# Reordered start-up of the input projections: one-piece first load, unscaled key/value evacuation scaled later, and a new timetable for table loads, query/key rotation and attention steps

A Trainium2 kernel in Tile, reviewed for correctness before it was run.

## The reference

~~~python
import math
import jax, jax.numpy as jnp
from jax import lax
import numpy as np
D_MODEL = 2048
BATCH = 1
SEQ = 256
DEPTH = 1
MIX_WIDTH = D_MODEL
HEAD_DIM = 128
ATTN_WIDTH = MIX_WIDTH // 2
ATTN_HEADS = ATTN_WIDTH // HEAD_DIM
KV_HEADS = 2
GQA_GROUP = ATTN_HEADS // KV_HEADS
WINDOW = 128
ATTN_BLOCK = 128
ROPE_THETA = 10000.0
GLA_WIDTH = MIX_WIDTH - ATTN_WIDTH
GLA_HEADS = 4
GLA_KEY_WIDTH = GLA_WIDTH // 2
GLA_DK = GLA_KEY_WIDTH // GLA_HEADS
GLA_DV = GLA_WIDTH // GLA_HEADS
GLA_DECAY_RANK = 16
GLA_GATE_NORMALIZER = 16.0
GLA_CHUNK = 64
D_FF = 5632
CONV_WIDTH = 3
NORM_EPS = 1e-6
IN_WIDTHS = (ATTN_WIDTH,
             KV_HEADS * HEAD_DIM,
             KV_HEADS * HEAD_DIM,
             GLA_KEY_WIDTH,
             GLA_KEY_WIDTH,
             GLA_WIDTH,
             GLA_WIDTH,
             GLA_DECAY_RANK,
             GLA_DECAY_RANK)
IN_TOTAL = sum(IN_WIDTHS)
kernel_name = "hymba_style_swa_gla_convffn_encoder"
def rms_norm(x, g):
    xf = x.astype(jnp.float32)
    y = xf * lax.rsqrt(jnp.mean(xf * xf, axis=-1, keepdims=True) + NORM_EPS)
    return (y * g.astype(jnp.float32)).astype(x.dtype)
def rope(x, pos):
    half = x.shape[-1] // 2
    inv = 1.0 / (ROPE_THETA ** (jnp.arange(half, dtype=jnp.float32) / half))
    ang = pos.astype(jnp.float32)[:, None] * inv[None, :]
    cos = jnp.cos(ang)[:, None, :]
    sin = jnp.sin(ang)[:, None, :]
    xf = x.astype(jnp.float32)
    x1, x2 = xf[..., :half], xf[..., half:]
    return jnp.concatenate([x1 * cos - x2 * sin, x2 * cos + x1 * sin], axis=-1).astype(x.dtype)
def window_attention(q, k, v, sink):
    B, T, HQ, D = q.shape
    nb = T // ATTN_BLOCK
    qb = q.reshape(B, nb, ATTN_BLOCK, KV_HEADS, GQA_GROUP, D)
    pad = ((0, 0), (ATTN_BLOCK, ATTN_BLOCK), (0, 0), (0, 0))
    kb = jnp.pad(k, pad).reshape(B, nb + 2, ATTN_BLOCK, KV_HEADS, D)
    vb = jnp.pad(v, pad).reshape(B, nb + 2, ATTN_BLOCK, KV_HEADS, D)
    kw = jnp.concatenate([kb[:, :-2], kb[:, 1:-1], kb[:, 2:]], axis=2)
    vw = jnp.concatenate([vb[:, :-2], vb[:, 1:-1], vb[:, 2:]], axis=2)
    s = jnp.einsum('bnqhgd,bnshd->bhgnqs', qb, kw).astype(jnp.float32) * (D ** -0.5)
    qi = jnp.arange(ATTN_BLOCK)[:, None]
    sj = jnp.arange(3 * ATTN_BLOCK)[None, :]
    rel = sj - ATTN_BLOCK - qi
    kpos = jnp.arange(nb)[:, None, None] * ATTN_BLOCK - ATTN_BLOCK + sj[None]
    mask = (jnp.abs(rel) <= WINDOW)[None] & (kpos >= 0) & (kpos < T)
    s = jnp.where(mask, s, -jnp.inf)
    sk = sink.astype(jnp.float32).reshape(KV_HEADS, GQA_GROUP)[None, :, :, None, None, None]
    m = jnp.maximum(jnp.max(s, axis=-1, keepdims=True), sk)
    p = jnp.exp(s - m)
    p = p / (jnp.sum(p, axis=-1, keepdims=True) + jnp.exp(sk - m))
    o = jnp.einsum('bhgnqs,bnshd->bnqhgd', p.astype(v.dtype), vw)
    return o.reshape(B, T, HQ * D)
def gla_chunked(q, k, v, g, strict):
    B, H, T, DK = q.shape
    DV = v.shape[-1]
    C = GLA_CHUNK
    n = T // C
    q = q.reshape(B, H, n, C, DK)
    k = k.reshape(B, H, n, C, DK)
    g = g.reshape(B, H, n, C, DK)
    v = v.reshape(B, H, n, C, DV)
    b = jnp.cumsum(g, axis=3)
    b_last = b[:, :, :, -1:, :]
    b_ref = b[:, :, :, C // 2:C // 2 + 1, :]
    a = jnp.einsum('bhnid,bhnjd->bhnij', q * jnp.exp(b - b_ref), k * jnp.exp(b_ref - b))
    mask = jnp.tril(jnp.ones((C, C), dtype=bool), -1 if strict else 0)
    a = jnp.where(mask, a, 0.0)
    o_intra = jnp.einsum('bhnij,bhnje->bhnie', a, v)
    q_in = q * jnp.exp(b)
    k_out = k * jnp.exp(b_last - b)
    chunk_decay = jnp.exp(b_last[:, :, :, 0, :])
    def step(state, inp):
        qc, kc, vc, dc = inp
        o = jnp.einsum('bhid,bhde->bhie', qc, state)
        state = state * dc[..., None] + jnp.einsum('bhjd,bhje->bhde', kc, vc)
        return state, o
    s0 = jnp.zeros((B, H, DK, DV), jnp.float32)
    xs = (jnp.moveaxis(q_in, 2, 0), jnp.moveaxis(k_out, 2, 0),
          jnp.moveaxis(v, 2, 0), jnp.moveaxis(chunk_decay, 2, 0))
    _, o_inter = lax.scan(step, s0, xs)
    o_inter = jnp.moveaxis(o_inter, 0, 2)
    return (o_intra + o_inter).reshape(B, H, T, DV)
def bidirectional_gla(q, k, v, lr_f, lr_b, wa2_f, ba_f, wa2_b, ba_b, gate, out_norm_g):
    B, T, _ = q.shape
    f32 = jnp.float32
    def heads(t, d):
        return jnp.transpose(t.astype(f32).reshape(B, T, GLA_HEADS, d), (0, 2, 1, 3))
    qh = heads(q, GLA_DK) * (GLA_DK ** -0.5)
    kh = heads(k, GLA_DK)
    vh = heads(v, GLA_DV)
    g_f = jax.nn.log_sigmoid((lr_f @ wa2_f + ba_f).astype(f32)) / GLA_GATE_NORMALIZER
    g_b = jax.nn.log_sigmoid((lr_b @ wa2_b + ba_b).astype(f32)) / GLA_GATE_NORMALIZER
    gf = heads(g_f, GLA_DK)
    gb = heads(g_b, GLA_DK)
    o_fwd = gla_chunked(qh, kh, vh, gf, strict=False)
    flip = lambda t: jnp.flip(t, axis=2)
    o_bwd = flip(gla_chunked(flip(qh), flip(kh), flip(vh), flip(gb), strict=True))
    o = jnp.transpose(o_fwd + o_bwd, (0, 2, 1, 3)).astype(v.dtype)
    o = rms_norm(o, out_norm_g)
    o = o * jax.nn.silu(gate.reshape(B, T, GLA_HEADS, GLA_DV))
    return o.reshape(B, T, GLA_WIDTH)
def conv_gated_ffn(h, w_up, conv_w, conv_b, w_down):
    u = h @ w_up
    up_ = jnp.pad(u, ((0, 0), (1, 1), (0, 0)))
    u = up_[:, :-2] * conv_w[0] + up_[:, 1:-1] * conv_w[1] + up_[:, 2:] * conv_w[2] + conv_b
    gate, val = jnp.split(u, 2, axis=-1)
    return (jax.nn.silu(gate) * val) @ w_down
def hybrid_layer(x, norm1_g, w_in, q_norm_g, k_norm_g, sink, wa2_f, ba_f, wa2_b, ba_b,
                 gla_out_norm_g, w_out, norm2_g, w_up, conv_w, conv_b, w_down):
    B, T, _ = x.shape
    pos = jnp.arange(T, dtype=jnp.int32)
    h = rms_norm(x, norm1_g)
    proj = h @ w_in
    offsets = []
    acc = 0
    for w in IN_WIDTHS[:-1]:
        acc += w
        offsets.append(acc)
    q_a, k_a, v_a, q_g, k_g, v_g, gate_g, lr_f, lr_b = jnp.split(proj, offsets, axis=-1)
    qa = rope(rms_norm(q_a.reshape(B, T, ATTN_HEADS, HEAD_DIM), q_norm_g), pos)
    ka = rope(rms_norm(k_a.reshape(B, T, KV_HEADS, HEAD_DIM), k_norm_g), pos)
    va = v_a.reshape(B, T, KV_HEADS, HEAD_DIM)
    o_attn = window_attention(qa, ka, va, sink)
    o_gla = bidirectional_gla(q_g, k_g, v_g, lr_f, lr_b, wa2_f, ba_f, wa2_b, ba_b,
                              gate_g, gla_out_norm_g)
    x = x + jnp.concatenate([o_attn, o_gla], axis=-1) @ w_out
    x = x + conv_gated_ffn(rms_norm(x, norm2_g), w_up, conv_w, conv_b, w_down)
    return x
def setup_inputs(seed: int = 0) -> dict:
    key = jax.random.key(seed)
    ks = jax.random.split(key, 20)
    f32 = jnp.float32
    L = DEPTH
    def nrm(k, shape, scale):
        return jax.random.normal(k, shape, f32) * scale
    return {
        "x": nrm(ks[0], (BATCH, SEQ, D_MODEL), 1.0),
        "norm1_g": 1.0 + nrm(ks[1], (L, D_MODEL), 0.02),
        "w_in": nrm(ks[2], (L, D_MODEL, IN_TOTAL), D_MODEL ** -0.5),
        "attn_q_norm_g": 1.0 + nrm(ks[3], (L, HEAD_DIM), 0.02),
        "attn_k_norm_g": 1.0 + nrm(ks[4], (L, HEAD_DIM), 0.02),
        "attn_sink": nrm(ks[5], (L, ATTN_HEADS), 0.5),
        "gla_wa2_fwd": nrm(ks[6], (L, GLA_DECAY_RANK, GLA_KEY_WIDTH), GLA_DECAY_RANK ** -0.5),
        "gla_ba_fwd": nrm(ks[7], (L, GLA_KEY_WIDTH), 0.1),
        "gla_wa2_bwd": nrm(ks[8], (L, GLA_DECAY_RANK, GLA_KEY_WIDTH), GLA_DECAY_RANK ** -0.5),
        "gla_ba_bwd": nrm(ks[9], (L, GLA_KEY_WIDTH), 0.1),
        "gla_out_norm_g": 1.0 + nrm(ks[10], (L, GLA_DV), 0.02),
        "w_out": nrm(ks[11], (L, MIX_WIDTH, D_MODEL), MIX_WIDTH ** -0.5),
        "norm2_g": 1.0 + nrm(ks[12], (L, D_MODEL), 0.02),
        "w_up": nrm(ks[13], (L, D_MODEL, 2 * D_FF), D_MODEL ** -0.5),
        "conv_w": nrm(ks[14], (L, CONV_WIDTH, 2 * D_FF), CONV_WIDTH ** -0.5),
        "conv_b": nrm(ks[15], (L, 2 * D_FF), 0.02),
        "w_down": nrm(ks[16], (L, D_FF, D_MODEL), D_FF ** -0.5),
    }
def reference(x, norm1_g, w_in, attn_q_norm_g, attn_k_norm_g, attn_sink, gla_wa2_fwd,
              gla_ba_fwd, gla_wa2_bwd, gla_ba_bwd, gla_out_norm_g, w_out, norm2_g,
              w_up, conv_w, conv_b, w_down):
    for l in range(DEPTH):
        x = hybrid_layer(x, norm1_g[l], w_in[l], attn_q_norm_g[l], attn_k_norm_g[l],
                         attn_sink[l], gla_wa2_fwd[l], gla_ba_fwd[l], gla_wa2_bwd[l],
                         gla_ba_bwd[l], gla_out_norm_g[l], w_out[l], norm2_g[l],
                         w_up[l], conv_w[l], conv_b[l], w_down[l])
    return x
_drawn_inputs = setup_inputs
def setup_inputs(seed=0):
    import zlib
    import numpy as np
    out = dict(_drawn_inputs(seed))
    spreads = {}
    factors = {'norm1_g': 3.018,
     'attn_q_norm_g': 8.0,
     'attn_k_norm_g': 8.0,
     'attn_sink': 8.0,
     'gla_ba_fwd': 4.279,
     'gla_ba_bwd': 4.352,
     'gla_out_norm_g': 6.323,
     'norm2_g': 4.137,
     'conv_b': 4.122}
    for name, (base, spread) in spreads.items():
        noise = np.random.default_rng([zlib.crc32(name.encode()), seed]).standard_normal(out[name].shape)
        drawn = base * np.exp(spread * noise) if base else spread * noise
        out[name] = __import__('jax').numpy.asarray(drawn.astype(out[name].dtype))
    for name, factor in factors.items():
        out[name] = (out[name] * factor).astype(out[name].dtype)
    return out
~~~

## The kernel before

This version passed the check below.

~~~python
from contextlib import ExitStack
import numpy as np
import concourse.bass as bass
import concourse.tile as tile
from concourse import mybir
from concourse._compat import with_exitstack
F32 = mybir.dt.float32
F32R = mybir.dt.float32r
BF16 = mybir.dt.bfloat16
U32 = mybir.dt.uint32
U16 = mybir.dt.uint16
AF = mybir.ActivationFunctionType
ALU = mybir.AluOpType
AX = mybir.AxisListType
PSUM = bass.MemoryType.PSUM
A = slice(None)
P = 128
T = 256
DM = 2048
NKT = DM // P
HEADS = 8
KVH = 2
GH = 4
DFF = 5632
NFF = DFF // P
EPS = 1e-6
WCOLS = 1024
IN_CHUNKS = [
    ("kv", [(1024, 512)], 512),
    ("qa0", [(0, 512)], 512),
    ("qa1", [(512, 512)], 512),
    ("lk0", [(4608, 32), (2048, 240)], 272),
    ("lk1", [(2288, 272)], 272),
    ("qg", [(1536, 512)], 512),
    ("vg0", [(2560, 512)], 512),
    ("vg1", [(3072, 512)], 512),
    ("gt0", [(3584, 512)], 512),
    ("gt1", [(4096, 512)], 512),
]
def in_units(ci):
    return [1] * 16 if ci == 0 else [3] * 5 + [1] if ci in (3, 4) else [2] * 8
C_COS, C_SIN, C_MASK, C_MF, C_MB = 0, 256, 512, 1024, 1280
C_QG, C_QGS, C_KG, C_KGS = 1536, 1664, 1792, 1920
NCST = 2048
R_ID, R_SINK, R_GN, R_G2, R_CW, R_CB, R_LO = 0, 128, 136, 392, 408, 672, 760
NPRM = 762
@with_exitstack
def tile_hymba_layer(
    ctx: ExitStack,
    tc: tile.TileContext,
    n1: bass.AP,
    xr: bass.AP,
    wi: bass.AP,
    wo: bass.AP,
    wu: bass.AP,
    wd: bass.AP,
    dec: bass.AP,
    cst: bass.AP,
    prm: bass.AP,
    wa: bass.AP,
    out: bass.AP,
):
    nc = tc.nc
    V, S, G, PE = nc.vector, nc.scalar, nc.gpsimd, nc.tensor
    pers = ctx.enter_context(tc.tile_pool(name="pers", bufs=1))
    ar = ctx.enter_context(tc.tile_pool(name="ar", bufs=17))
    wp = ctx.enter_context(tc.tile_pool(name="wp", bufs=3))
    wk = ctx.enter_context(tc.tile_pool(name="wk", bufs=2))
    sm = ctx.enter_context(tc.tile_pool(name="sm", bufs=2))
    pacc = ctx.enter_context(tc.tile_pool(name="pacc", bufs=4, space=PSUM))
    paux = ctx.enter_context(tc.tile_pool(name="paux", bufs=4, space=PSUM))
    def arena(shape, dt, name):
        return ar.tile(shape, dt, name=name, tag="ar")
    def work(shape, dt, name, tag="wk", bufs=None):
        return wk.tile(shape, dt, name=name, tag=tag, bufs=bufs or (4 if tag == "wk" else 2))
    def acc(name):
        return pacc.tile([P, 512], F32, name=name, tag="acc")
    def aux(name):
        return paux.tile([P, 512], F32, name=name, tag="aux")
    def raw(name):
        return wp.tile([P, WCOLS], F32, name=name, tag="raw", bufs=4)
    last = {}
    def weights(flat, first, cols, name):
        r = raw(f"r{name}")
        last["SP"] = nc.sync.dma_start(out=r[:, :cols], in_=flat[first : first + P * cols].rearrange("(p c) -> p c", p=P))
        hi = wp.tile([P, WCOLS], F32R, name=f"h{name}", tag="hi", bufs=4)
        lo = wp.tile([P, WCOLS], F32R, name=f"l{name}", tag="lo")
        with tc.high_priority(offset=1500):
            last["ACT"] = S.activation(hi[:, :cols], r[:, :cols], AF.Copy)
            last["DVE"] = V.tensor_tensor(lo[:, :cols], r[:, :cols], hi[:, :cols].bitcast(F32), ALU.subtract)
        return hi, lo
    def in_order(later, earlier):
        tc.add_manual_dep(
            later.ins, earlier.ins.name, mybir.DependencyInfo(mybir.DependencyClass.NoSync, mybir.DependencyReason.DATA),
            reason="order",
        )
    def after(engine, ins):
        in_order(ins, last[engine])
    def split(hi, lo, src):
        S.activation(hi, src, AF.Copy)
        V.tensor_tensor(lo, src, hi.bitcast(F32), ALU.subtract)
    def product(d, a, b, start=True, stop=True):
        PE.matmul(d, a[0], b[0], start=start, stop=False)
        PE.matmul(d, a[0], b[1], start=False, stop=False)
        PE.matmul(d, a[1], b[0], start=False, stop=stop)
    def both(tiles, *index):
        return [x[index] for x in tiles]
    g1 = pers.tile([P, NKT], F32, name="g1")
    nc.scalar.dma_start(out=g1, in_=n1)
    prm_sb = pers.tile([P, NPRM], F32, name="prm_sb")
    ident = prm_sb[:, R_ID : R_ID + P]
    sink = prm_sb[:, R_SINK : R_SINK + 8]
    gn = prm_sb[:, R_GN : R_GN + 256]
    g2 = prm_sb[:, R_G2 : R_G2 + 16]
    cw = prm_sb[:, R_CW : R_CW + 264].rearrange("p (j n) -> p j n", j=3)
    cb = prm_sb[:, R_CB : R_CB + 88]
    hh, hl = [], []
    for i in range(2):
        hh.append(arena([P, 8, T], F32R, f"hh{i}"))
        hl.append(arena([P, 8, T], F32R, f"hl{i}"))
    def first_weights(kt):
        r = raw(f"ri0{kt}")
        src = wi[kt * P * 768 : (kt + 1) * P * 768].rearrange("(p c) -> p c", p=P)
        for a, b in ((512, 768), (0, 512)) if kt == 0 else ((0, 768),):
            last["SP"] = nc.sync.dma_start(out=r[:, a:b], in_=src[:, a:b])
        hi = wp.tile([P, WCOLS], F32R, name=f"hi0{kt}", tag="hi", bufs=4)
        lo = wp.tile([P, WCOLS], F32R, name=f"li0{kt}", tag="lo")
        w, x, g = r[:, :512], r[:, 512:768], g1[:, kt : kt + 1]
        xh, xl = hh[kt // 8][:, kt % 8], hl[kt // 8][:, kt % 8]
        with tc.high_priority(offset=1500):
            first = S.activation(xh, x, AF.Copy, scale=g)
            last["ACT"] = S.activation(hi[:, :512], w, AF.Copy)
            in_order(last["ACT"], first)
            V.tensor_tensor(lo[:, :512], w, hi[:, :512].bitcast(F32), ALU.subtract)
            last["DVE"] = V.scalar_tensor_tensor(out=xl, in0=x, scalar=g, in1=xh.bitcast(F32), op0=ALU.mult, op1=ALU.subtract)
        return hi, lo
    ones = pers.tile([P, P], F32, name="ones")
    V.memset(ones, 1.0)
    mhalf = pers.tile([P, 32], F32, name="mhalf")
    V.memset(mhalf, -0.5)
    act0 = sm.tile([P, 1], F32, name="act0", tag="act0")
    S.activation(act0, ones[:, 0:1], AF.Exp)
    warm = aux("warm")
    for i in range(9):
        PE.matmul(warm[:, :P], ones, ones, start=True, stop=True)
    ssq1 = pers.tile([P, 2, 4], F32, name="ssq1")
    rstd1 = pers.tile([P, 2], F32, name="rstd1")
    def inv_sqrt(dst, src, mul, add, n):
        t = sm.tile([P, 32], F32, name="isq", tag="isq")
        V.tensor_scalar(t[:, :n], src, mul, add, op0=ALU.mult, op1=ALU.add)
        G.tensor_tensor(dst, t[:, :n], mhalf[:, :n], op=ALU.pow)
    xrows = []
    def load_rows(c):
        if c % 2 == 0:
            xrows.append(arena([P, 2, 1024], F32, f"xq{c}"))
        after("SP", nc.sync.dma_start(out=xrows[c // 2][:, c % 2], in_=xr[c]))
    def token_square(c):
        for t in range(2):
            junk = work([P, 512], BF16, "junkx")
            after("ACT", S.activation(
                junk, xrows[c // 2][:, c % 2, t * 512 : t * 512 + 512], AF.Square, accum_out=ssq1[:, t, c : c + 1]
            ))
    def token_norm():
        s1 = sm.tile([P, 2], F32, name="s1", tag="s1")
        V.tensor_reduce(s1, ssq1, AX.X, ALU.add)
        inv_sqrt(rstd1, s1, 1.0 / DM, EPS, 2)
    cst_sb = arena([P, NCST], F32, "cst_sb")
    dec_sb = arena([P, 4, 384], F32R, "dec_sb")
    wa_sb = arena([P, 1024], F32, "wa_sb")
    def load_consts():
        after("SP", nc.sync.dma_start(out=prm_sb, in_=prm))
    def load_tables(i):
        sl = slice(i * 1024, i * 1024 + 1024)
        after("SP", nc.sync.dma_start(out=cst_sb[:, sl], in_=cst[:, sl]))
    def load_decay(i):
        r = raw(f"dec{i}")
        nc.sync.dma_start(out=r[:, :768], in_=dec[i])
        V.tensor_copy(dec_sb[:, 2 * i : 2 * i + 2].rearrange("p a c -> p (a c)"), r[:, :768])
    def load_wa():
        nc.sync.dma_start(out=wa_sb, in_=wa)
    in_first = [0]
    hooks = {}
    def at(ci, u, fn, *args):
        hooks.setdefault((ci, u), []).append((fn, args))
    def run_hooks(ci, u):
        for fn, args in hooks.get((ci, u), ()):
            fn(*args)
    def project(ci):
        name, _, width = IN_CHUNKS[ci]
        ps = [acc(f"p{name}{t}")[:, :width] for t in range(2)]
        kt = 0
        for u, per in enumerate(in_units(ci)):
            run_hooks(ci, u)
            if ci == 0:
                hi, lo = first_weights(kt)
                in_first[0] += P * 768
            else:
                hi, lo = weights(wi, in_first[0], per * width, f"i{name}{u}")
                in_first[0] += P * per * width
            for k in range(per):
                a, o = kt // 8, kt % 8
                wh, wl = hi[:, k * width : (k + 1) * width], lo[:, k * width : (k + 1) * width]
                for t in range(2):
                    xh = hh[a][:, o, t * P : t * P + P]
                    xl = hl[a][:, o, t * P : t * P + P]
                    PE.matmul(ps[t], xh, wh, start=(kt == 0), stop=False)
                    PE.matmul(ps[t], xh, wl, start=False, stop=False)
                    PE.matmul(ps[t], xl, wh, start=False, stop=(kt == NKT - 1))
                kt += 1
        return ps
    def evac(dst, src, t, func=AF.Copy):
        with tc.high_priority(offset=1500):
            S.activation(dst, src, func, scale=rstd1[:, t : t + 1])
    rope_kg = arena([P, 2, 1024], F32, "rope_kg")
    rope = rope_kg[:, 0].rearrange("p (a b c d) -> p a b c d", a=2, b=2, c=2)
    kg_sb = rope_kg[:, 1].rearrange("p (t c) -> p t c", t=2)
    def rope_tables():
        for r, (a, b) in enumerate(((C_QG, C_QGS), (C_KG, C_KGS))):
            for t in range(2):
                for i, (c, g) in enumerate(((C_COS, a), (C_SIN, b))):
                    after("DVE", V.tensor_tensor(
                        rope[:, r, t, i], cst_sb[:, c + t * P : c + t * P + P], cst_sb[:, g : g + P], ALU.mult
                    ))
    def rotate(src, n, which, t, name):
        a = rope[:, which, t, 0].unsqueeze(1).broadcast_to([P, n, P])
        b = rope[:, which, t, 1].unsqueeze(1)
        r = work([P, 4, P], F32, f"ro{name}")
        s = work([P, 4, P], F32, f"rs{name}")
        V.tensor_tensor(r[:, :n], src, a, ALU.mult)
        V.tensor_tensor(s[:, :n, 0:64], src[:, :, 64:128], b[:, :, 0:64].broadcast_to([P, n, 64]), ALU.mult)
        V.tensor_tensor(s[:, :n, 64:128], src[:, :, 0:64], b[:, :, 64:128].broadcast_to([P, n, 64]), ALU.mult)
        V.tensor_tensor(r[:, :n], r[:, :n], s[:, :n], ALU.add)
        return r
    def head_ssq(src, n, dst, name):
        sq = work([P, 4, P], F32, f"sq{name}")
        V.tensor_tensor(sq[:, :n], src, src, ALU.mult)
        V.tensor_reduce(dst, sq[:, :n], AX.X, ALU.add)
    kv_gq = arena([P, 2, 2, 512], F32, "kv_gq")
    kv_sb, gq_sb = kv_gq[:, 0], kv_gq[:, 1]
    qa_sb = arena([P, 2, 2, 512], F32, "qa_sb")
    kvr = arena([P, 4, 2, T], F32R, "kvr")
    kT, vv = (kvr[:, 0], kvr[:, 1]), (kvr[:, 2], kvr[:, 3])
    qT = [arena([P, HEADS, T], F32R, f"qT{i}") for i in range(2)]
    rsq = pers.tile([P, 2, HEADS], F32, name="rsq")
    oah = arena([P, HEADS, T], F32R, "oah")
    oal = arena([P, HEADS, T], F32R, "oal")
    def keys():
        rot = []
        for t in range(2):
            k = kv_sb[:, t, 0:256].rearrange("p (h d) -> p h d", h=KVH)
            ss = sm.tile([P, KVH], F32, name="ssk", tag="ssk")
            rk = sm.tile([P, KVH], F32, name="rk", tag="rk")
            head_ssq(k, KVH, ss, f"k{t}")
            inv_sqrt(rk, ss, 1.0 / P, EPS, KVH)
            r = rotate(k, KVH, 1, t, f"k{t}")
            for h in range(KVH):
                V.tensor_scalar(r[:, h], r[:, h], rk[:, h : h + 1], None, op0=ALU.mult)
            rot.append(r)
        yield
        pt = aux("ptk")
        ptv = pt.rearrange("p (h s) -> p h s", h=KVH)
        for t in range(2):
            for h in range(KVH):
                PE.transpose(ptv[:, h, t * P : t * P + P], rot[t][:, h], ident)
        split(*kT, ptv)
        split(*vv, kv_sb[:, :, 256:512])
    def queries(g):
        rot = []
        for t in range(2):
            q = qa_sb[:, g, t].rearrange("p (h d) -> p h d", h=4)
            ss = sm.tile([P, 4], F32, name="ssq", tag="ssq")
            head_ssq(q, 4, ss, f"q{g}{t}")
            inv_sqrt(rsq[:, t, 4 * g : 4 * g + 4], ss, 1.0, P * EPS, 4)
            rot.append(rotate(q, 4, 0, t, f"q{g}{t}"))
        yield
        for t in range(2):
            pt = aux(f"ptq{g}{t}")
            for h in range(4):
                PE.transpose(pt[:, h * P : h * P + P], rot[t][:, h], ident)
            split(*both(qT, A, slice(4 * g, 4 * g + 4), slice(t * P, t * P + P)), pt.rearrange("p (h s) -> p h s", h=4))
    pair_ps = {}
    def attend(h):
        kv = h // 4
        pss = aux(f"pss{h}")
        sc = work([P, 2, T], F32, f"sc{h}", "sc", 3)
        m = sm.tile([P, 8], F32, name="m", tag="m", bufs=3)
        for t in range(2):
            product(pss[:, t * T : t * T + T], both(qT, A, h, slice(t * P, t * P + P)), both(kT, A, kv))
        for t in range(2):
            V.tensor_tensor_reduce(
                sc[:, t], pss[:, t * T : t * T + T], cst_sb[:, C_MASK + t * T : C_MASK + t * T + T],
                rsq[:, t, h : h + 1], sink[:, h : h + 1], ALU.add, ALU.max, m[:, t : t + 1],
            )
        V.tensor_scalar(m[:, 2:4], m[:, 0:2], -1.0, None, op0=ALU.mult)
        for t in range(2):
            S.activation(sc[:, t], sc[:, t], AF.Exp, bias=m[:, 2 + t : 3 + t], accum_out=m[:, 4 + t : 5 + t])
        S.activation(m[:, 6:8], m[:, 0:2], AF.Exp, bias=sink[:, h : h + 1], scale=-1.0)
        V.tensor_tensor(m[:, 4:6], m[:, 4:6], m[:, 6:8], ALU.add)
        V.reciprocal(m[:, 6:8], m[:, 4:6])
        for t in range(2):
            V.tensor_scalar(sc[:, t], sc[:, t], m[:, 6 + t : 7 + t], None, op0=ALU.mult)
        yield
        pp = aux(f"pp{h}")
        for t in range(2):
            for k in range(2):
                PE.transpose(pp[:, k * T + t * P : k * T + t * P + P], sc[:, t, k * P : k * P + P], ident)
        pT = work([P, 2, 2, T], F32R, f"pT{h}", "pT")
        split(pT[:, 0], pT[:, 1], pp.rearrange("p (k s) -> p k s", k=2))
        yield
        if h % 2 == 0:
            pair_ps[0] = aux(f"po{h}")
        po = pair_ps[0]
        for k in range(2):
            product(
                po[:, (h % 2) * T : (h % 2) * T + T], both(vv, A, k, slice(kv * P, kv * P + P)),
                (pT[:, 0, k], pT[:, 1, k]), start=(k == 0), stop=(k == 1),
            )
        if h % 2 == 1:
            split(oah[:, h - 1 : h + 1], oal[:, h - 1 : h + 1], po.rearrange("p (k s) -> p k s", k=2))
    lr_sb = pers.tile([P, 2, P], F32, name="lr_sb")
    V.memset(lr_sb[:, :, 96:P], 1.0)
    gkT = arena([P, 2, GH, T], F32, "gkT")
    gh = arena([P, 2, 1024], F32R, "gh")
    gl = arena([P, 2, 1024], F32R, "gl")
    vg = arena([P, 2, 1024], F32, "vg")
    ogh = arena([P, HEADS, T], F32R, "ogh")
    ogl = arena([P, HEADS, T], F32R, "ogl")
    sg = arena([P, 2, 1024], F32, "sg")
    atr = [arena([P, GH, 4, P], F32R, f"atr{i}") for i in range(2)]
    vgr = [arena([P, 2, 1024], F32R, f"vgr{i}") for i in range(2)]
    o_sb = arena([P, GH, 2, T], F32, "o_sb")
    def gates():
        pl = aux("pl")
        for t in range(2):
            PE.transpose(pl[:, t * P : t * P + P], lr_sb[:, t], ident)
        lrr = work([P, 2, T], F32R, "lrr")
        war = arena([P, 2, 1024], F32R, "war")
        for i, (x, src) in enumerate(((lrr, pl[:, :T]), (war, wa_sb))):
            S.activation(x[:, 0], src, AF.Copy)
            V.scalar_tensor_tensor(
                out=x[:, 1], in0=x[:, 0].bitcast(F32), scalar=prm_sb[:, R_LO + i : R_LO + i + 1], in1=src, op0=ALU.mult, op1=ALU.add
            )
        yield
        mn = arena([P, 4, 512], F32, "mn")
        na = arena([P, 4, 512], F32, "na")
        for t in range(2):
            for d in range(2):
                pz = aux(f"pz{t}{d}")
                PE.matmul(pz, lrr[:, 1, t * P : t * P + P], war[:, 1, d * 512 : d * 512 + 512], start=True, stop=True)
                m, n = mn[:, 2 * t + d], na[:, 2 * t + d]
                V.tensor_scalar(m, pz, 0.0, None, op0=ALU.min)
                V.scalar_tensor_tensor(out=n, in0=m, scalar=2.0, in1=pz, op0=ALU.mult, op1=ALU.subtract)
                S.activation(n, n, AF.Exp)
        S.activation(na, na, AF.Ln, bias=ones[:, 0:1])
        for t in range(2):
            m, n = mn[:, 2 * t : 2 * t + 2], na[:, 2 * t : 2 * t + 2]
            V.tensor_tensor(m, m, n, ALU.subtract)
            h = gh[:, t].rearrange("p (d c) -> p d c", d=2)
            S.activation(h, m, AF.Copy)
            V.tensor_tensor(gl[:, t].rearrange("p (d c) -> p d c", d=2), m, h.bitcast(F32), ALU.subtract)
    def gla_keys():
        yield
        for i in range(2):
            pk = aux(f"pk{i}")
            for j in range(2):
                for t in range(2):
                    hd = 2 * i + j
                    PE.transpose(pk[:, j * T + t * P : j * T + t * P + P], kg_sb[:, t, hd * P : hd * P + P], ident)
            S.activation(gkT[:, 0, 2 * i : 2 * i + 2].rearrange("p h s -> p (h s)"), pk, AF.Copy)
    def gla_queries():
        yield
        for t in range(2):
            q = gq_sb[:, t].rearrange("p (h d) -> p h d", h=GH)
            pq = aux(f"pgq{t}")
            for h in range(GH):
                PE.transpose(pq[:, h * P : h * P + P], q[:, h], ident)
            S.activation(
                gkT[:, 1, :, t * P : t * P + P], pq.rearrange("p (h s) -> p h s", h=GH), AF.Copy, scale=float(P) ** -0.5
            )
    PARTS = (
        (((0, 0, 128, 192, 1.0), (192, 1, 320, 192, 1.0), (256, 0, 0, 128, -1.0)),
         ((0, 0, 128, 64, 1.0), (64, 1, 192, 320, 1.0), (256, 0, 0, 128, -1.0))),
        (((0, 1, 128, 192, 1.0), (192, 0, 320, 192, 1.0), (256, 1, 0, 128, -1.0)),
         ((0, 1, 128, 64, 1.0), (64, 0, 192, 320, 1.0), (256, 1, 0, 128, -1.0))),
    )
    def scaled(h, t, es):
        for d in range(2):
            pe = aux(f"pe{h}{d}{t}")
            for j, src in enumerate((gh, gl)):
                PE.matmul(
                    pe[:, :384], src[:, t, d * 512 + h * P : d * 512 + h * P + P], dec_sb[:, 2 * d + t],
                    start=(j == 0), stop=(j == 1),
                )
            for at, role, to, n, sign in PARTS[d][t]:
                e = es[:, role, t].rearrange("p a s -> p (a s)")
                S.activation(e[:, to : to + n], pe[:, at : at + n], AF.Exp, scale=sign)
        for role in range(2):
            e = es[:, role, t]
            V.tensor_tensor(e, e, gkT[:, role, h, t * P : t * P + P].unsqueeze(1).broadcast_to([P, 4, P]), ALU.mult)
    def mix(h):
        es = arena([P, 2, 2, 4, P], F32, f"es{h}")
        scaled(h, 0, es)
        yield
        scaled(h, 1, es)
        yield
        def blk(role, t, what):
            return es[:, role, t, (0, 1 + t, 2 - t, 3)[what]]
        p1 = aux(f"p1{h}")
        p2 = aux(f"p2{h}")
        for s in range(2):
            for t in range(2):
                lv = 2 if s == t else 1
                PE.matmul(p1[:, (2 * s + t) * P : (2 * s + t + 1) * P], blk(0, s, lv), blk(1, t, lv), start=True, stop=True)
        for f in range(2):
            for t in range(2):
                PE.matmul(p2[:, (2 * f + t) * P : (2 * f + t + 1) * P], blk(0, t, 3 * f), blk(1, t, 3 - 3 * f), start=True, stop=True)
        at = work([P, 4, P], F32, f"at{h}", "sc", 3)
        S.activation(at.rearrange("p a s -> p (a s)"), p1, AF.Copy)
        diag = at[:, 0::3]
        for f, c in enumerate((C_MF, C_MB)):
            V.copy_predicated(
                diag, cst_sb[:, c : c + 256].bitcast(U32).rearrange("p (a s) -> p a s", a=2),
                p2[:, 2 * f * P : (2 * f + 2) * P].rearrange("p (a s) -> p a s", a=2),
            )
        split(atr[0][:, h], atr[1][:, h], at)
    def retrieve(h):
        po = aux(f"pog{h}")
        for t in range(2):
            for s in range(2):
                product(
                    po[:, t * T : t * T + T], both(atr, A, h, 2 * s + t), both(vgr, A, s, slice(h * T, h * T + T)),
                    start=(s == 0), stop=(s == 1),
                )
        o = o_sb[:, h]
        S.activation(o.rearrange("p t e -> p (t e)"), po, AF.Copy)
        ss = sm.tile([P, 2], F32, name="sso", tag="sso", bufs=4)
        rs = sm.tile([P, 2], F32, name="rso", tag="rso", bufs=4)
        for t in range(2):
            junk = work([P, T], BF16, "junko")
            S.activation(junk, o[:, t], AF.Square, accum_out=ss[:, t : t + 1])
        inv_sqrt(rs, ss, 1.0 / T, EPS, 2)
        yield
        for t in range(2):
            V.scalar_tensor_tensor(
                out=o[:, t], in0=o[:, t], scalar=rs[:, t : t + 1], in1=sg[:, t, h * T : h * T + T], op0=ALU.mult, op1=ALU.mult
            )
        yield
        pt = aux(f"pto{h}")
        for t in range(2):
            for e in range(2):
                PE.transpose(pt[:, e * T + t * P : e * T + t * P + P], o[:, t, e * P : e * P + P], ident)
        split(ogh[:, 2 * h : 2 * h + 2], ogl[:, 2 * h : 2 * h + 2], pt.rearrange("p (k s) -> p k s", k=2))
    def store(ci, ps):
        for t in range(2):
            if ci >= 8:
                c = ci - 8
                d = sg[:, t, c * 512 : c * 512 + 512]
                evac(d, ps[t], t, AF.Silu)
                dv = d.rearrange("p (h e) -> p h e", h=2)
                V.tensor_tensor(dv, dv, gn.unsqueeze(1).broadcast_to([P, 2, 256]), ALU.mult)
            elif ci == 3:
                evac(
                    lr_sb[:, t, 0:96].rearrange("p (a r) -> p a r", a=3), ps[t][:, 0:32].unsqueeze(1).broadcast_to([P, 3, 32]), t
                )
                evac(kg_sb[:, t, 0:240], ps[t][:, 32:272], t)
            else:
                evac(
                    (kv_sb[:, t], qa_sb[:, 0, t], qa_sb[:, 1, t], None, kg_sb[:, t, 240:512],
                     gq_sb[:, t], vg[:, t, 0:512], vg[:, t, 512:1024])[ci], ps[t], t,
                )
            if ci in (6, 7):
                sl = slice((ci - 6) * 512, (ci - 5) * 512)
                split(vgr[0][:, t, sl], vgr[1][:, t, sl], vg[:, t, sl])
    running = {}
    def go(*names):
        for name in names:
            if name not in running:
                fn = {"A": attend, "Q": queries, "M": mix, "R": retrieve}.get(name[0])
                running[name] = fn(int(name[1])) if fn else {"k": keys, "g": gates, "gk": gla_keys, "gq": gla_queries}[name]()
            next(running[name], None)
    for c, u in enumerate((6, 9, 12, 15)):
        at(0, u, load_rows, c)
    at(1, 2, load_tables, 0)
    at(1, 4, load_tables, 1)
    at(1, 6, load_consts)
    for c in range(4):
        at(1, c + 2, token_square, c)
    at(1, 6, token_norm)
    at(1, 7, rope_tables)
    at(2, 0, go, "k")
    at(2, 1, go, "k")
    at(2, 2, load_decay, 0)
    at(2, 4, load_decay, 1)
    at(2, 6, load_wa)
    plan = {
        (2, 0): "Q0", (2, 2): "Q0", (2, 3): "A0", (2, 4): "A1", (2, 5): "A0 A2", (2, 6): "A1 A0", (2, 7): "A3 A2",
        (3, 0): "A1 Q1", (3, 1): "A2 A3", (3, 3): "A3 Q1", (3, 4): "A4", (3, 5): "A5",
        (4, 0): "g A4", (4, 1): "g A6", (4, 2): "A4 A5", (4, 3): "A7", (4, 4): "A5 A6", (4, 5): "gk",
        (5, 0): "gk A7 A6", (5, 2): "A7 gq",
        (6, 0): "gq", (6, 1): "M0", (6, 2): "M0", (6, 3): "M1", (6, 4): "M0", (6, 5): "M1", (6, 6): "M2", (6, 7): "M1",
        (7, 0): "M2", (7, 1): "M3", (7, 2): "M2", (7, 3): "M3", (7, 5): "M3", (7, 6): "R0", (7, 7): "R1",
        (8, 1): "R2", (8, 2): "R3",
        (9, 1): "R0", (9, 2): "R0 R1", (9, 3): "R1", (10, 1): "R2 R3", (10, 2): "R2", (10, 3): "R3",
    }
    for (ci, u), names in plan.items():
        at(ci, u, go, *names.split())
    first_ps = project(0)
    at(1, 7, store, 0, first_ps)
    for ci in range(1, len(IN_CHUNKS)):
        store(ci, project(ci))
    x1 = [arena([P, 2, 2, 512], F32, f"x1{i}") for i in range(2)]
    xs = [arena([P, 4, 2, T], F32R, f"xs{i}") for i in range(4)]
    ssq2 = pers.tile([P, 2, 4], F32, name="ssq2")
    first = 0
    for c in range(4):
        xres = raw(f"xres{c}")
        nc.sync.dma_start(out=xres[:, :1024], in_=xr[c])
        ps = [acc(f"po{c}{t}") for t in range(2)]
        for u in range(NKT // 2):
            if c == 0:
                run_hooks(10, u)
            hi, lo = weights(wo, first, 1024, f"o{c}{u}")
            first += P * 1024
            for k in range(2):
                kt = 2 * u + k
                sh, sl = (oah, oal) if kt < 8 else (ogh, ogl)
                for t in range(2):
                    a = sh[:, kt % 8, t * P : t * P + P]
                    b = sl[:, kt % 8, t * P : t * P + P]
                    wh, wl = hi[:, k * 512 : k * 512 + 512], lo[:, k * 512 : k * 512 + 512]
                    PE.matmul(ps[t], a, wh, start=(kt == 0), stop=False)
                    PE.matmul(ps[t], a, wl, start=False, stop=False)
                    PE.matmul(ps[t], b, wh, start=False, stop=(kt == NKT - 1))
        x1c = x1[c // 2][:, c % 2]
        for t in range(2):
            V.tensor_tensor(x1c[:, t], ps[t], xres[:, t * 512 : t * 512 + 512], ALU.add)
            junk = work([P, 512], BF16, "junk2")
            S.activation(junk, x1c[:, t], AF.Square, accum_out=ssq2[:, t, c : c + 1])
        for i in range(2):
            pt = aux(f"ptx{c}{i}")
            for j in range(2):
                for t in range(2):
                    n = (2 * i + j) * P
                    PE.transpose(pt[:, j * T + t * P : j * T + t * P + P], x1c[:, t, n : n + P], ident)
            for j in range(2):
                n = 4 * c + 2 * i + j
                h = xs[n // 4][:, n % 4, 0]
                S.activation(h, pt[:, j * T : j * T + T], AF.Copy, scale=g2[:, n : n + 1])
                V.scalar_tensor_tensor(
                    out=xs[n // 4][:, n % 4, 1], in0=pt[:, j * T : j * T + T], scalar=g2[:, n : n + 1],
                    in1=h.bitcast(F32), op0=ALU.mult, op1=ALU.subtract,
                )
    s2 = pers.tile([P, 2], F32, name="s2")
    rstd2 = pers.tile([P, 2], F32, name="rstd2")
    V.tensor_reduce(s2, ssq2, AX.X, ALU.add)
    inv_sqrt(rstd2, s2, 1.0 / DM, EPS, 2)
    gts = [arena([P, 2, 4, T], F32R, f"g{i}") for i in range(NFF // 4)]
    planes, turned = {}, {}
    def up(ch):
        ps = [acc(f"pu{ch}{t}") for t in range(2)]
        for u in range(NKT // 2):
            hi, lo = weights(wu, ch * DM * 512 + u * P * 1024, 1024, f"u{ch}_{u}")
            behind(8 * ch + u)
            for k in range(2):
                kt = 2 * u + k
                wh, wl = hi[:, k * 512 : k * 512 + 512], lo[:, k * 512 : k * 512 + 512]
                for t in range(2):
                    a = xs[kt // 4][:, kt % 4, 0, t * P : t * P + P]
                    b = xs[kt // 4][:, kt % 4, 1, t * P : t * P + P]
                    PE.matmul(ps[t], a, wh, start=(kt == 0), stop=False)
                    PE.matmul(ps[t], a, wl, start=False, stop=False)
                    PE.matmul(ps[t], b, wh, start=False, stop=(kt == NKT - 1))
        planes[ch] = []
        for t in range(2):
            us = work([P, 512], F32, f"us{ch}{t}", "wk", 4)
            pl = work([P, 2, 512], U16, f"pl{ch}{t}", "wk", 4)
            with tc.high_priority(offset=1500):
                S.activation(us, ps[t], AF.Copy, scale=rstd2[:, t : t + 1])
            V.tensor_copy(pl, us.bitcast(U16).rearrange("p (n h) -> p h n", h=2))
            planes[ch].append(pl)
    def turn(ch, t):
        if t == 0:
            turned[ch] = work([P, 2, 4, T], U16, f"uT{ch}", "pT")
        after("ACT", nc.scalar.dma_start_transpose(
            turned[ch].rearrange("p h j s -> p (h j) s")[:, :, t * P : t * P + P], planes[ch][t].rearrange("p h n -> p (h n)")
        ))
    def behind(unit):
        ch, u = unit // 8 - 1, unit % 8
        if u in (4, 5) and 0 <= ch < NFF // 2:
            turn(ch, u - 4)
        if u == 2 and 0 <= ch - 1 < NFF // 2:
            convolve(ch - 1)
    def convolve(ch):
        cs = []
        for half in range(2):
            v = work([P, 2, T], F32, f"v{ch}{half}", "sc", 3)
            after("DVE", V.tensor_copy(
                v.rearrange("p j s -> p (j s)").bitcast(U16).rearrange("p (n h) -> p h n", h=2),
                turned[ch][:, :, 2 * half : 2 * half + 2].rearrange("p h j s -> p h (j s)"),
            ))
            c = work([P, 2, T], F32, f"c{ch}{half}", "sc", 3)
            for j in range(2):
                n = half * NFF + 2 * ch + j
                S.activation(c[:, j], v[:, j], AF.Identity, bias=cb[:, n : n + 1], scale=cw[:, 1, n : n + 1])
                V.scalar_tensor_tensor(
                    out=c[:, j, 1:T], in0=v[:, j, 0 : T - 1], scalar=cw[:, 0, n : n + 1], in1=c[:, j, 1:T], op0=ALU.mult, op1=ALU.add
                )
                V.scalar_tensor_tensor(
                    out=c[:, j, 0 : T - 1], in0=v[:, j, 1:T], scalar=cw[:, 2, n : n + 1], in1=c[:, j, 0 : T - 1], op0=ALU.mult, op1=ALU.add
                )
            cs.append(c)
        S.activation(cs[0], cs[0], AF.Silu)
        V.tensor_tensor(cs[1], cs[0], cs[1], ALU.mult)
        f = 2 * ch
        gt = gts[f // 4]
        split(gt[:, 0, f % 4 : f % 4 + 2], gt[:, 1, f % 4 : f % 4 + 2], cs[1])
    for ch in range(NFF // 2):
        up(ch)
    first = 0
    for c in range(4):
        ps = [acc(f"pd{c}{t}") for t in range(2)]
        for u in range(NFF // 2):
            hi, lo = weights(wd, first, 1024, f"d{c}{u}")
            if c == 0:
                behind(4 * NFF + u)
            first += P * 1024
            order = [(k, t) for k in range(2) for t in range(2)]
            if u == NFF // 2 - 1:
                order.sort(key=lambda o: o[1])
            for k, t in order:
                kt = 2 * u + k
                gt = gts[kt // 4]
                a = gt[:, 0, kt % 4, t * P : t * P + P]
                b = gt[:, 1, kt % 4, t * P : t * P + P]
                wh, wl = hi[:, k * 512 : k * 512 + 512], lo[:, k * 512 : k * 512 + 512]
                PE.matmul(ps[t], a, wh, start=(kt == 0), stop=False)
                PE.matmul(ps[t], a, wl, start=False, stop=False)
                PE.matmul(ps[t], b, wh, start=False, stop=(kt == NFF - 1))
        x1c = x1[c // 2][:, c % 2]
        for t in range(2):
            pieces = 2 if (c, t) == (3, 1) else 1
            w = 512 // pieces
            for i in range(pieces):
                sl = slice(i * w, i * w + w)
                V.tensor_tensor(x1c[:, t, sl], ps[t][:, sl], x1c[:, t, sl], ALU.add)
                q = nc.scalar if i == 0 and pieces == 2 else nc.sync
                q.dma_start(out=out[t * P : t * P + P, c * 512 + i * w : c * 512 + i * w + w], in_=x1c[:, t, sl])
def _constants():
    half = P // 2
    inv = (1.0 / (np.float32(10000.0) ** (np.arange(half, dtype=np.float32) / np.float32(half)))).astype(np.float32)
    ang = (np.arange(T, dtype=np.float32)[:, None] * inv[None]).astype(np.float32)
    cos, sin = np.cos(ang).astype(np.float32), np.sin(ang).astype(np.float32)
    cos = np.concatenate([cos, cos], 1).reshape(2, P, P).transpose(1, 0, 2).reshape(P, 256)
    sin = np.concatenate([-sin, sin], 1).reshape(2, P, P).transpose(1, 0, 2).reshape(P, 256)
    q = np.arange(T)
    mask = np.where(np.abs(q[:, None] - q[None]) <= 128, 0.0, -1e30).astype(np.float32)
    mask = mask.reshape(2, P, T).transpose(1, 0, 2).reshape(P, 512)
    i = np.arange(P)
    s, t = i[:, None], i[None]
    same = (s // 64) == (t // 64)
    mf = np.tile((same & (s <= t)).astype(np.float32), (1, 2))
    mb = np.tile((same & (s > t)).astype(np.float32), (1, 2))
    r, c = i[:, None], i[None]
    o = (c // 64) * 64
    cum = ((r >= o) & (r <= c)).astype(np.float32)
    cumx = ((r >= o) & (r < c)).astype(np.float32)
    f3 = cum - ((r >= o) & (r <= o + 32))
    b3 = cumx - ((r >= o) & (r < o + 31))
    suf_f = (r > c).astype(np.float32)
    pre_f = (r <= c).astype(np.float32)
    suf_b = (r >= c).astype(np.float32)
    pre_b = (r < c).astype(np.float32)
    odd = c >= 64
    even_r = r < 64
    k2 = np.where(odd, (pre_b.astype(bool) & ~even_r), (suf_f.astype(bool) & even_r))
    q2 = np.where(odd, (pre_f.astype(bool) & ~even_r), (suf_b.astype(bool) & even_r))
    banks = [
        [suf_f, k2[:, :64], q2[:, 64:], f3], [k2[:, :64], q2[:, 64:], pre_f, f3],
        [suf_b, q2[:, :64], k2[:, 64:], b3], [q2[:, :64], k2[:, 64:], pre_b, b3],
    ]
    dec = np.stack([np.concatenate(b, 1) for b in banks], 1).astype(np.float32) / np.float32(16.0)
    dec = dec.reshape(P, 2, 768).transpose(1, 0, 2)
    return [np.ascontiguousarray(a, np.float32) for a in (cos, sin, mask, mf, mb, dec)]
def _units(w, sizes):
    n, k, parts = w.shape[1], 0, []
    for per in sizes:
        parts.append(w[k : k + per * P].reshape(per, P, n).transpose(1, 0, 2).reshape(-1))
        k += per * P
    return np.concatenate(parts)
def kernel(**inputs):
    import concourse.bacc as bacc
    from concourse.bass_utils import run_bass_kernel_spmd
    a = {n: np.asarray(v) for n, v in inputs.items()}
    x = a["x"][0]
    xt = x.T
    xr = x.reshape(2, P, 4, 512).transpose(2, 1, 0, 3).reshape(4, P, 1024)
    w = a["w_in"][0]
    wi = np.concatenate([
        _units(np.concatenate([w[:, f : f + n] for f, n in parts] + ([xt] if ci == 0 else []), 1), in_units(ci))
        for ci, (_, parts, _) in enumerate(IN_CHUNKS)
    ])
    w = a["w_out"][0]
    wo = np.concatenate([_units(w[:, c * 512 : c * 512 + 512], [2] * (NKT // 2)) for c in range(4)])
    w = a["w_up"][0]
    w = w.reshape(DM, 2, NFF // 2, 2 * P).transpose(2, 0, 1, 3).reshape(NFF // 2, DM, 512)
    wu = np.concatenate([_units(w[c], [2] * (NKT // 2)) for c in range(NFF // 2)])
    w = a["w_down"][0]
    wd = np.concatenate([_units(w[:, c * 512 : c * 512 + 512], [2] * (NFF // 2)) for c in range(4)])
    cos, sin, mask, mf, mb, dec = _constants()
    def rows(v):
        return np.broadcast_to(v[None], (P, v.shape[0]))
    swap = np.r_[64:128, 0:64]
    qg, kg = a["attn_q_norm_g"][0], a["attn_k_norm_g"][0]
    cst = np.concatenate([cos, sin, mask, mf, mb, rows(qg), rows(qg[swap]), rows(kg), rows(kg[swap])], 1)
    cwt = a["conv_w"][0].reshape(3, 2 * NFF, P).transpose(2, 0, 1).reshape(P, 264)
    lows = np.zeros((P, 2), np.float32)
    lows[32:64, 0] = lows[64:96, 1] = lows[97, 1] = -1.0
    prm = np.concatenate([
        np.eye(P, dtype=np.float32), rows(a["attn_sink"][0]), rows(a["gla_out_norm_g"][0]),
        a["norm2_g"][0].reshape(NKT, P).T,
        cwt, a["conv_b"][0].reshape(2 * NFF, P).T, lows,
    ], 1)
    wa = np.zeros((P, 1024), np.float32)
    for r in (0, 32, 64):
        wa[r : r + 16, :512] = a["gla_wa2_fwd"][0]
        wa[r + 16 : r + 32, 512:] = a["gla_wa2_bwd"][0]
    wa[96:98, :512] = a["gla_ba_fwd"][0]
    wa[96:98, 512:] = a["gla_ba_bwd"][0]
    nc = bacc.Bacc("TRN2", target_bir_lowering=False, num_devices=1)
    arrays, args = {}, []
    for name, v in (("n1", a["norm1_g"][0].reshape(NKT, P).T), ("xr", xr), ("wi", wi), ("wo", wo), ("wu", wu), ("wd", wd),
                    ("dec", dec), ("cst", cst), ("prm", prm), ("wa", wa)):
        v = np.ascontiguousarray(v)
        arrays[f"in_{name}_dram"] = v
        args.append(nc.dram_tensor(f"in_{name}_dram", v.shape, mybir.dt.from_np(v.dtype), kind="ExternalInput").ap())
    args.append(nc.dram_tensor("out_0_dram", (T, DM), F32, kind="ExternalOutput").ap())
    with tile.TileContext(nc, schedule_with_timeline_sim=True) as tc:
        tile_hymba_layer(tc, *args)
    r = run_bass_kernel_spmd(nc, [arrays], core_ids=[0])
    return r.results[0]["out_0_dram"].reshape(1, T, DM)
~~~

## The change

The change aims to keep the start of the kernel on the weight stream. The first input unit arrives in one DMA, with its scaled activation computed on the vector engine. The row loads for the first RMS norm move out of the first projection into the second, and the constant tables move later still. The key/value PSUM is therefore evacuated unscaled and multiplied by `rstd1` in SBUF once that is known, and the first query chunk is stored at the same point. The attention, gate and decay-table steps are shifted to match.

~~~diff
--- before.py
+++ after.py
@@ -120,18 +120,19 @@
         hl.append(arena([P, 8, T], F32R, f"hl{i}"))
     def first_weights(kt):
         r = raw(f"ri0{kt}")
         src = wi[kt * P * 768 : (kt + 1) * P * 768].rearrange("(p c) -> p c", p=P)
-        for a, b in ((512, 768), (0, 512)) if kt == 0 else ((0, 768),):
-            last["SP"] = nc.sync.dma_start(out=r[:, a:b], in_=src[:, a:b])
+        last["SP"] = nc.sync.dma_start(out=r[:, :768], in_=src)
         hi = wp.tile([P, WCOLS], F32R, name=f"hi0{kt}", tag="hi", bufs=4)
         lo = wp.tile([P, WCOLS], F32R, name=f"li0{kt}", tag="lo")
         w, x, g = r[:, :512], r[:, 512:768], g1[:, kt : kt + 1]
         xh, xl = hh[kt // 8][:, kt % 8], hl[kt // 8][:, kt % 8]
         with tc.high_priority(offset=1500):
-            first = S.activation(xh, x, AF.Copy, scale=g)
+            if kt == 0:
+                V.tensor_scalar(xh, x, g, None, op0=ALU.mult)
+            else:
+                S.activation(xh, x, AF.Copy, scale=g)
             last["ACT"] = S.activation(hi[:, :512], w, AF.Copy)
-            in_order(last["ACT"], first)
             V.tensor_tensor(lo[:, :512], w, hi[:, :512].bitcast(F32), ALU.subtract)
             last["DVE"] = V.scalar_tensor_tensor(out=xl, in0=x, scalar=g, in1=xh.bitcast(F32), op0=ALU.mult, op1=ALU.subtract)
         return hi, lo
     ones = pers.tile([P, P], F32, name="ones")
@@ -207,8 +208,15 @@
                     PE.matmul(ps[t], xh, wl, start=False, stop=False)
                     PE.matmul(ps[t], xl, wh, start=False, stop=(kt == NKT - 1))
                 kt += 1
         return ps
+    def kv_raw(ps):
+        for t in range(2):
+            with tc.high_priority(offset=1500):
+                S.activation(kv_sb[:, t], ps[t], AF.Copy)
+    def kv_scale():
+        for t in range(2):
+            S.activation(kv_sb[:, t], kv_sb[:, t], AF.Copy, scale=rstd1[:, t : t + 1])
     def evac(dst, src, t, func=AF.Copy):
         with tc.high_priority(offset=1500):
             S.activation(dst, src, func, scale=rstd1[:, t : t + 1])
     rope_kg = arena([P, 2, 1024], F32, "rope_kg")
@@ -464,9 +472,9 @@
                 )
                 evac(kg_sb[:, t, 0:240], ps[t][:, 32:272], t)
             else:
                 evac(
-                    (kv_sb[:, t], qa_sb[:, 0, t], qa_sb[:, 1, t], None, kg_sb[:, t, 240:512],
+                    (None, qa_sb[:, 0, t], qa_sb[:, 1, t], None, kg_sb[:, t, 240:512],
                      gq_sb[:, t], vg[:, t, 0:512], vg[:, t, 512:1024])[ci], ps[t], t,
                 )
             if ci in (6, 7):
                 sl = slice((ci - 6) * 512, (ci - 5) * 512)
@@ -477,38 +485,42 @@
             if name not in running:
                 fn = {"A": attend, "Q": queries, "M": mix, "R": retrieve}.get(name[0])
                 running[name] = fn(int(name[1])) if fn else {"k": keys, "g": gates, "gk": gla_keys, "gq": gla_queries}[name]()
             next(running[name], None)
-    for c, u in enumerate((6, 9, 12, 15)):
-        at(0, u, load_rows, c)
-    at(1, 2, load_tables, 0)
-    at(1, 4, load_tables, 1)
-    at(1, 6, load_consts)
     for c in range(4):
-        at(1, c + 2, token_square, c)
-    at(1, 6, token_norm)
-    at(1, 7, rope_tables)
-    at(2, 0, go, "k")
-    at(2, 1, go, "k")
-    at(2, 2, load_decay, 0)
-    at(2, 4, load_decay, 1)
-    at(2, 6, load_wa)
+        at(1, c + 4, load_rows, c)
+        at(1, c + 5, token_square, c) if c < 3 else at(2, 0, token_square, c)
+    at(2, 1, token_norm)
+    at(2, 2, kv_scale)
+    at(2, 1, load_tables, 0)
+    at(2, 2, load_tables, 1)
+    at(2, 3, load_consts)
+    at(2, 4, rope_tables)
+    at(2, 4, go, "k")
+    at(2, 5, go, "k")
+    at(3, 2, load_wa)
+    at(4, 1, load_decay, 0)
+    at(4, 3, load_decay, 1)
     plan = {
-        (2, 0): "Q0", (2, 2): "Q0", (2, 3): "A0", (2, 4): "A1", (2, 5): "A0 A2", (2, 6): "A1 A0", (2, 7): "A3 A2",
-        (3, 0): "A1 Q1", (3, 1): "A2 A3", (3, 3): "A3 Q1", (3, 4): "A4", (3, 5): "A5",
-        (4, 0): "g A4", (4, 1): "g A6", (4, 2): "A4 A5", (4, 3): "A7", (4, 4): "A5 A6", (4, 5): "gk",
-        (5, 0): "gk A7 A6", (5, 2): "A7 gq",
+        (2, 4): "Q0", (2, 6): "Q0", (2, 7): "A0", (3, 0): "A1", (3, 1): "A0 A2", (3, 2): "A1 A0",
+        (3, 3): "A3 A2", (3, 4): "A1 Q1", (3, 5): "A2 A3", (4, 0): "g", (4, 1): "g A3 Q1", (4, 2): "A4",
+        (4, 3): "A5", (4, 4): "A4", (4, 5): "A6 gk", (5, 0): "gk A4 A5", (5, 1): "A7", (5, 2): "A5 A6 gq",
+        (5, 4): "A7 A6", (5, 6): "A7",
         (6, 0): "gq", (6, 1): "M0", (6, 2): "M0", (6, 3): "M1", (6, 4): "M0", (6, 5): "M1", (6, 6): "M2", (6, 7): "M1",
         (7, 0): "M2", (7, 1): "M3", (7, 2): "M2", (7, 3): "M3", (7, 5): "M3", (7, 6): "R0", (7, 7): "R1",
         (8, 1): "R2", (8, 2): "R3",
         (9, 1): "R0", (9, 2): "R0 R1", (9, 3): "R1", (10, 1): "R2 R3", (10, 2): "R2", (10, 3): "R3",
     }
     for (ci, u), names in plan.items():
         at(ci, u, go, *names.split())
     first_ps = project(0)
-    at(1, 7, store, 0, first_ps)
+    at(1, 2, kv_raw, first_ps)
     for ci in range(1, len(IN_CHUNKS)):
-        store(ci, project(ci))
+        ps = project(ci)
+        if ci == 1:
+            at(2, 2, store, ci, ps)
+        else:
+            store(ci, ps)
     x1 = [arena([P, 2, 2, 512], F32, f"x1{i}") for i in range(2)]
     xs = [arena([P, 4, 2, T], F32R, f"xs{i}") for i in range(4)]
     ssq2 = pers.tile([P, 2, 4], F32, name="ssq2")
     first = 0
~~~

## The check

The check is the build for the chip, then a run in the instruction-level simulator with its race detector on. The run must end, and the outputs must be finite and agree with the reference within bounds. The ways it can end:

A. it passes
B. a data race: two accesses to the same memory (SBUF, PSUM or DRAM) that nothing orders, a PSUM bank conflict among them
C. a semaphore race: a wait that different increments can meet, or an increment or clear that is not ordered with a wait and can change what the wait sees
D. deadlock or hang: instructions wait on each other for ever, whether the build finds the cycle, the simulator stops, or the run times out
E. NaN or inf turns up in an output or on the way
F. wrong values: finite, but they differ from the reference by more than the check allows
G. a read of memory that was never written or still holds another tile's data, or an access out of bounds
H. the build refuses the kernel: no space, an operand or instruction that the hardware rules do not allow, or a check of the builder such as low-precision accumulation
I. the chip stops the program with an error

## The review, before the run

**Arena slots (17, tag "ar"), the riskiest part.** The new first-write order is hh0, hl0, hh1, hl1, kv_gq, xq0, xq2, cst_sb, qa_sb, rope_kg, kvr, qT0, qT1, wa_sb, oah, oal, war, dec_sb, mn, na, gh, gl, gkT.
- The tight point is `gl` in the second step of `gates` at (4,1).
- xq0 and xq2 are free after `token_square`, and qa_sb is free after Q1's first step at (3,4).
- wa_sb is free once `war` is written, and `war` once the four `pz` matmuls are done.
- What remains is four hh/hl tiles, kv_gq, cst, rope_kg, kvr, two qT, oah, oal, dec, mn, na, gh and gl: exactly 17.
- None of those releases waits on anything first written later, so there is no cycle. The old order also peaked at 17 here.
- `gkT` at (5,0) makes 16, because mn and na are gone. Attention now ends at (5,6), still before `es0` at (6,1), so the later order is unchanged.

**Tag "wk" (4).** At (2,4) `keys` leaves two rotated tiles, and `queries(0)` then reaches four live tiles before its last `s`. That `s` waits for the key transposes at (2,5). Those need only `ident` and an aux bank, so they can go first; the old plan had the same sequence. Q1's two rotated tiles now survive across `lrr` at (4,0), which makes three live.

**Tags "sc" (3) and "pT" (2).** `sc0`, `sc1` and `sc2` need three at most. `pT` reaches two at (3,2) "A1 A0", (3,3) and (5,4) "A7 A6". In each case the next allocation follows a step that frees one.

**PSUM.**
- pacc has four banks. `kv_raw` at (1,2) frees the key/value pair before `project(2)`. The qa0 pair stays until `store` at (2,2) and is needed again only by `project(3)`.
- `rstd1`, which that store needs, depends only on loads and squares placed earlier.
- In paux, `po2` is held from (3,5) to (4,1) while `pl` and the `pz` tiles pass through the other three banks. They drain without it.
- `pair_ps[0]` always goes from an even head to the next odd one: A0/A1, A2/A3, A4/A5, A6/A7.

**Hook order.** Lists run in registration order.
- `load_rows(c)` at (1,c+4) precedes its square. Square 3 is at (2,0), `token_norm` at (2,1), then `kv_scale` and `store(1)` at (2,2).
- The late `at(2, 2, store, ci, ps)` is registered before `project(2)` runs and binds its own `ps`.
- Both table halves precede `rope_tables` at (2,4). `load_consts` at (2,3) precedes `ident` at (2,5) and `sink` at (2,7).
- `load_wa` at (3,2) precedes `g` at (4,0). Both decay loads precede M0 at (6,1).
- Chunks 3 and 4 have six units, and no hook uses a unit above 5 there.

**Generator steps.** `keys`, both `queries`, `gates`, `gla_keys` and `gla_queries` get two calls each. Each of A0 to A7 gets three. Q1 finishes at (4,1), before A4 begins at (4,2).

**Ordering edges.** The deleted `in_order(last["ACT"], first)` was only a preference between two ACT copies. `xl` still reads `xh` through a tracked dependency. `after` edges still point to earlier instructions on the same queue, and none of those waits on the norm.

**Dtypes and numerics.** `V.tensor_scalar(xh, x, g, None, op0=ALU.mult)` writes F32R from the vector engine, as `dec_sb` and every `lo` already do. The scalar is a [P, 1] fp32 operand, as the Trainium skill's page "VectorE: DVE Perf Modes" allows. The residual subtracts the stored `xh`. Storing key/value sums as fp32 and scaling in place gives the same product. `kv_scale` is called once, before `keys` reads `kv_sb`.

**Uninitialised reads.** The single DMA covers all 768 columns. All eight `ssq1` entries are written before the reduce. `gq_sb` shares its tile with `kv_sb` but is read only after `store(5)`.

The least trustworthy place is the zero-margin arena count at `gl`. It closes because `qa_sb`, `wa_sb` and `war` all retire without it.

Chances: A 87%, B 2%, C 1%, D 4%, E 1%, F 2%, G 1%, H 2%, I 0%.

Forecast: A.

## The result

The version passed the check. It also gave the right result on a Trainium2 chip.

## An earlier try

An earlier version of this change read memory that it had not written, or went out of bounds:

~~~text
RuntimeError: Attempt to read data for sbuf tensor rstd1_100 (id: 16) accessed memory that's uninitialized
~~~

From that version to this one:

~~~diff
--- before.py
+++ after.py
@@ -515,7 +515,11 @@
     first_ps = project(0)
     at(1, 2, kv_raw, first_ps)
     for ci in range(1, len(IN_CHUNKS)):
-        store(ci, project(ci))
+        ps = project(ci)
+        if ci == 1:
+            at(2, 2, store, ci, ps)
+        else:
+            store(ci, ps)
     x1 = [arena([P, 2, 2, 512], F32, f"x1{i}") for i in range(2)]
     xs = [arena([P, 4, 2, T], F32R, f"xs{i}") for i in range(4)]
     ssq2 = pers.tile([P, 2, 4], F32, name="ssq2")
~~~

## Which parts matter

Each of these was run through the same check:

- the change without its part at lines 124 to 125 (from `for a, b in ((512, 768), (0, 512)) if kt == 0 else ((0, 768),):`) of the kernel before: passed the check
- the change without its part at lines 131 to 133 (from `first = S.activation(xh, x, AF.Copy, scale=g)`) of the kernel before: passed the check

## Why

**When `rstd1` becomes valid.** The evidence settles this place. In the kernel before, `token_norm` ran at (1,6), inside `project(1)`, so `store(1)` straight after `project(1)` read a written `rstd1`. The change moves the row loads to (1,4) through (1,7), the last square to (2,0) and `token_norm` to (2,1), which is inside `project(2)`. Every use of `rstd1` then has to come after that hook in code order.

The earlier try differs from this version only in the loop hunk. It kept `store(ci, project(ci))`. For `ci == 1` that call's `evac` reads `scale=rstd1[:, t : t + 1]` before `project(2)` has run a single hook. No write of `rstd1` had been traced, so no dependency could make the read wait. The simulator reported "Attempt to read data for sbuf tensor rstd1_100 (id: 16) accessed memory that's uninitialized".

This version uses `at(2, 2, store, ci, ps)`. It is registered after `project(1)` returns and before `project(2)` starts, so the hook runs one unit after the norm. From there the dependency on `rstd1` is an ordinary tracked one.

**Arguments of the late hook.** `at` stores `fn, args`, so `ci` and `ps` are bound at registration. A closure would have seen `ci == 2` while `project(2)` ran (not run).

**Key/value path.** `kv_raw` at (1,2) copies with no scale, so it needs no `rstd1` and frees the first accumulator pair early. `kv_scale` multiplies in place at (2,2), after the norm and before `keys` reads `kv_sb` at (2,4). A per-row factor gives the same product before or after the copy. Placing `kv_scale` at (2,0) would repeat the earlier try's fault, and placing it after (2,4) would give `keys` unscaled rows (neither run).

**Query path and PSUM.** `qa_sb[:, 0]` is stored at (2,2), and `queries(0)` reads it at (2,4). The accumulator tag has four banks, two per projection. The qa0 pair is read at (2,2), before `project(3)` first writes its own pair.

**Arena.** At `gl` in the second step of `gates` at (4,1), the live tiles are four hh/hl, `kv_gq`, `cst_sb`, `rope_kg`, `kvr`, two `qT`, `oah`, `oal`, `dec_sb`, `mn`, `na`, `gh` and `gl`. That is 17 of 17 slots. `qa_sb`, `wa_sb` and `war` all have their last readers earlier in the code, so none of their releases needs `gl`. One more long-lived tile there would leave `gl` waiting on something later (not run).

**First unit.** Restoring the two-piece load passes, and so does restoring the ScalarE copy with its `in_order` edge. Neither part is needed for correctness. In every version the dependency from `xh` to `xl` is tracked through the tile.

**Not settled.** No run perturbed the arena margin, the positions of the table, constant and decay loads, or the new attention timetable. For those there is only the pass and the counting. Whether the change is faster is not shown.

## On a chip

The result says this version also gave the right values on a Trainium2 chip, so correctness there rests on that run. What remains open is whether the new timetable saves time on the chip; nothing shown measures it.

## The review in hindsight

The forecast was right. The deciding step was the hook order: "Square 3 is at (2,0), `token_norm` at (2,1), then `kv_scale` and `store(1)` at (2,2)", together with the note that the late hook "is registered before `project(2)` runs and binds its own `ps`". The earlier try shows that exactly this placement separates the passing version from a failing one.

One point open to question is the weighting. The review called the arena count at `gl` "the least trustworthy place". The place shown to have failed once was the read of `rstd1`, and the list headed "Uninitialised reads" checks `ssq1` but leaves `rstd1` out. The ordering was still checked elsewhere in the review, so the conclusion did not suffer. The count of 17 itself holds up when the live tiles are listed again.

## What to carry to other kernels

When a change moves the producer of a small statistic later, list every reader of it in code order, including calls that sit outside the table of moved steps, such as a store after each projection. A read traced before the first write gets no wait on that write; in the earlier try the simulator reported uninitialised memory. When a call is deferred into a hook, check that it is registered before the hook runs and that its arguments are bound at registration.
